# A change to a kernel

A Trainium2 kernel in raw Bass. Each change is traced through the code before it is run; then its result is given, and at the end why.

## The inputs

From the reference program:

~~~python
D_MODEL = 1024
BATCH = 1
SEQ = 512
DEPTH = 2
HEAD_DIM = 64
N_HEADS_A = 8
N_HEADS_B = 8
N_KV_HEADS_B = 2
DILATED_BRANCHES = ((128, 1), (512, 4), (2048, 16))
WINDOW_B = 128
REL_BUCKETS = 32
REL_MAX_DIST = 1024
N_REL_HEADS = N_HEADS_A + N_HEADS_B
D_ATTN_IN = (3 * N_HEADS_A + N_HEADS_B + 2 * N_KV_HEADS_B) * HEAD_DIM
D_ATTN_OUT = (N_HEADS_A + N_HEADS_B) * HEAD_DIM
RWKV_HEAD = 64
RWKV_HEADS = D_MODEL // RWKV_HEAD
DECAY_LORA = 64
AAA_LORA = 64
GATE_LORA = 128
D_FF = 4 * D_MODEL
N_ATTN_LAYERS = (DEPTH + 1) // 2
N_RWKV_LAYERS = DEPTH // 2
NORM_EPS = 1e-6
GN_EPS = 64e-5
NEG_INF = -1e30
F32 = jnp.float32
DEPTH_2 = 1
PLE_DIM = 256
S5_WIDTH = 512
S5_GROUP = 16
S5_GROUPS = S5_WIDTH // S5_GROUP
S5_STATE = 64
S5_DT_MIN = 1e-3
S5_DT_MAX = 1e-1
LRU_WIDTH = 1280
LRU_HEADS = 10
LRU_HEAD_DIM = LRU_WIDTH // LRU_HEADS
LRU_C = 8.0
CONV_WIDTH = 4
IN_COLS = 2 * S5_WIDTH + 2 * LRU_WIDTH + 2 * D_MODEL
_drawn_inputs = setup_inputs
def setup_inputs(seed=0):
    out = dict(first_inputs(seed))
    for name, value in second_inputs(seed + 1).items():
        if name != "x":
            out[name + "_2"] = value
    return out
def setup_inputs(seed=0):
    import zlib
    import numpy as np
    out = dict(_drawn_inputs(seed))
    spreads = {}
    factors = {'attn_sink': 8.0,
     'rk_gn_b': 4.613,
     'rk_w1': 5.709,
     'rk_w2': 6.013,
     's5_a_re_2': 64.0,
     's5_a_im_2': 37.576,
     's5_log_dt_2': 45.056,
     's5_b_re_2': 52.864,
     's5_b_im_2': 54.632,
     's5_c_re_2': 52.768,
     's5_c_im_2': 51.952,
     'conv_b_2': 5.697,
     'lru_b_a_2': 44.761,
     'lru_b_x_2': 8.0,
     'g_post_2': 2.849}
    for name, (base, spread) in spreads.items():
        noise = np.random.default_rng([zlib.crc32(name.encode()), seed]).standard_normal(out[name].shape)
        drawn = base * np.exp(spread * noise) if base else spread * noise
        out[name] = __import__('jax').numpy.asarray(drawn.astype(out[name].dtype))
    for name, factor in factors.items():
        out[name] = (out[name] * factor).astype(out[name].dtype)
    return out
~~~

## The kernel

This version passes the check below. Parts that the changes do not touch are left out, as marked.

~~~python
from contextlib import ExitStack
import numpy as np
import concourse.bass as bass
from concourse import mybir
P = 128
SEQ = 512
D = 1024
DT = D // P
FF = 4 * D
FT = FF // P
HEAD = 64
NORM_EPS = 1e-6
# ... lines 13 to 19 left out
CH = 64
NCH = SEQ // CH
# ... lines 22 to 118 left out
for _name, _n in [("eps", 4), ("mean", 4), ("ident", P), ("head_sum", P), ("center", CH), ("iota", SEQ), ("carry", SEQ),
                  ("eye", CH), ("incl", 2 * CH), ("strict", 2 * CH),
                  ("level", 2 * LEVELS * CH)]:
# ... lines 122 to 124 left out
def constants():
# ... lines 126 to 128 left out
    heads = np.kron(np.eye(P // HEAD), np.ones((HEAD, HEAD)))
    put("mean", np.full((P, 4), 1.0 / D))
    put("head_sum", heads)
    put("ident", np.eye(P))
    put("iota", np.broadcast_to(np.arange(SEQ, dtype=np.float32), (P, SEQ)))
    put("carry", np.broadcast_to(np.arange(SEQ) % CH != 0, (P, SEQ)))
    row, col = np.arange(CH)[:, None], np.arange(CH)[None, :]
# ... lines 136 to 142 left out
    put("eye", both(np.eye(CH)))
    put("center", both(np.eye(HEAD) - 1.0 / HEAD))
# ... lines 145 to 163 left out
def program(nc, t, out):
    ctx = ExitStack()
    with ctx:
        def sb(name, width):
            return ctx.enter_context(nc.sbuf_tensor(name, [P, width], F32))
        sems = {}
        def sem(name):
            if name not in sems:
                sems[name] = ctx.enter_context(nc.semaphore(name))
            return sems[name]
        def rounded(name, buf, width, first=0, dtype=F32R):
# ... lines 175 to 177 left out
        ring_hi = ctx.enter_context(nc.sbuf_tensor("ring_hi", [P, RING * BLOCK + CH], F32R))
        h = sb("h", DT * SEQ)
        u = sb("u", DT * PAD + CH)
# ... lines 181 to 188 left out
        arena = sb("arena", ARENA + CH)
        ps = ctx.enter_context(nc.psum_tensor("ps", [P, 8 * SEQ], F32))
# ... lines 191 to 204 left out
        def bank(b, width=SEQ):
            return ps[:, b * SEQ:b * SEQ + width]
# ... lines 207 to 218 left out
        def const(name, i=0, width=P):
            return consts[:, CONSTS[name] + i * width:CONSTS[name] + (i + 1) * width]
# ... lines 221 to 237 left out
        def of_head(a, e):
            return a[e * HEAD:(e + 1) * HEAD, :]
        def chunks(a):
            return a.rearrange("p (c s) -> p c s", c=NCH)
# ... lines 242 to 245 left out
        def parts(d):
            return ps[:, 4 * d * SEQ:(4 * d + 2) * SEQ].rearrange("p (c x s) -> p c x s", c=NCH, x=2)
        def mask(name, i):
            return const(name, i, CH).unsqueeze(1).to_broadcast([P, NCH, CH])
# ... lines 250 to 252 left out
        def derived(at, n=1):
# ... lines 254 to 288 left out
        vTr = take(DT * SEQ)
# ... lines 290 to 296 left out
        mixes = [mix_r, kTr, mix_k, mix_r, vTr, mix_k]
        mix_parts = {0: (r_mix_hi, r_mix_lo), 2: (k_mix_hi, k_mix_lo)}
        top[0] = pair0
        ring_hi_values = rounded("ring_hi_values", ring_hi, RING * BLOCK + CH, dtype=F32)
        of_u, of_ring, of_ring_hi = [[b[:, n * SEQ:(n + 1) * SEQ] for n in range(RING * BLOCK // SEQ)]
                                     for b in (u, ring, ring_hi_values)]
        over_mixes = [take(SEQ) for _ in range(2 * DT)]
        beside = [take(SEQ) for _ in range((ARENA - top[0]) // SEQ - 1)] + [spare[:, :]]
        FEATURES = ["ka", "be", "ro", "kd", "al", "g"]
        homes = [of_u + of_ring_hi[4:], of_ring_hi[0:4] + over_mixes[0:8]]
        feats = [[{name: home[6 * d + n] for n, name in enumerate(FEATURES)} for d in range(2)] for home in homes]
# ... lines 308 to 322 stand in the diff
        o_sb, dev = beside[2:4], beside[4:6]
        joined = [arena[:, pair0 + (8 + 2 * d) * SEQ:pair0 + (10 + 2 * d) * SEQ].rearrange("p (n s) -> p n s", n=2)
                  for d in range(2)]
        for d in range(2):
            R[d]["Ma"], R[d]["alT"] = over_mixes[8 + 2 * d], over_mixes[9 + 2 * d]
            R[d]["M0"], R[d]["M1"] = [over_mixes[14:16], beside[0:2]][d]
            R[d]["Q"], R[d]["step"], R[d]["S"] = R[d]["Ma"], R[d]["alT"], R[d]["T"]
        v_u = [[sq[:, e * SEQ:(e + 1) * SEQ] for e in range(2)], of_ring[2:4]]
        p_end = [[take(NCH) for _ in range(2)] for _ in range(2)]
# ... lines 332 to 336 left out
        def pair_tile(buf, n):
            return buf[:, bass.ds(n(SEQ), SEQ)]
# ... lines 339 to 373 left out
        def key_width(n):
            first, end = key_blocks(n)
            return (end - first) * P
# ... lines 377 to 394 left out
        def _(sp):
# ... lines 396 to 400 left out
            def stream(first, end):
                b = first
                while b < end:
                    step, m = None, 1
                    while b >= RING and b + RING * (m + 1) <= end:
# ... lines 406 to 492 left out
        def _(pe):
            def dense(name, rhs, steps=1, rhs_ready=None, after=None, lead=None, midway=None):
# ... lines 495 to 498 left out
                def product(i, j, x):
# ... lines 500 to 507 left out
                    if rhs_ready is not None:
# ... lines 509 to 524 left out
                def step(i):
                    first = 0
                    if lead is not None:
# ... lines 528 to 538 left out
                    for j in range(first, per):
                        bank_free(i, j)
                        for x in range(k):
                            if midway is not None and x == k // 2:
# ... lines 543 to 545 left out
                        if after is not None:
# ... lines 547 to 553 left out
            def unit_products(n):
                for _ in range(n):
                    nc.tensor.matmul(bank(4)[:, 0:P], const("ident"), const("ident"), start=True, stop=True)
# ... lines 557 to 561 left out
            def mean_columns(squares, first, last, out=bank(7)):
                for b in range(BLOCKS):
                    mm = nc.tensor.matmul(out[:, b:b + 1], squares[:, b * P:(b + 1) * P], const("mean", 0, 1),
                                          start=first and b == 0, stop=last and b == BLOCKS - 1)
                mm.then_inc(sem("sq_used"), 1)
            def spread_root(n):
                pe.wait_ge(sem("root_inverted"), n + 1)
                for b in range(BLOCKS):
                    mm = nc.tensor.matmul(spread_bank(n)[:, b * P:(b + 1) * P], root_inverse(n)[:, b:b + 1].to_broadcast([P, P]),
                                          const("ident"), start=True, stop=True)
# ... lines 572 to 623 left out
            def scores(m):
                for e in range(2):
# ... lines 626 to 629 left out
                    rows, (first, end) = slice(e * HEAD, (e + 1) * HEAD), key_blocks(n)
                    keys = (i if half == 0 else 4) * SEQ
                    at = (i + 4 * half) * SEQ + qi * P
                    nc.tensor.matmul(bank(score_bank(n), key_width(n)), qT[rows, at:at + P],
                                     kT[rows, keys + first * P:keys + end * P], start=True, stop=True
                                     ).then_inc(sem("s_ready"), 1)
            def turn(n):
# ... lines 637 to 639 left out
                for x in range(key_width(n) // P):
                    tr = nc.tensor.transpose(bank(4 + n % 2)[:, x * P:(x + 1) * P],
                                             p_sb[n % 4][:, SINK_AT + x * P:SINK_AT + (x + 1) * P], const("ident"))
                tr.then_inc(sem("pt_ready"), 1)
            def values(m):
                i, half, qi, _ = unit(2 * m)
                first, end = key_blocks(2 * m)
# ... lines 647 to 650 left out
                for x in range(first, end):
                    for e in range(2):
                        at = x * 640 + (i * P if half == 0 else 512) + e * HEAD
                        mm = nc.tensor.matmul(bank(6 + half)[e * HEAD:(e + 1) * HEAD, qi * P:(qi + 1) * P],
                                              vtok[:, at:at + HEAD],
                                              pt_sb[(2 * m + e) % 4][:, (x - first) * P:(x - first + 1) * P],
                                              start=x == first, stop=x == end - 1)
# ... lines 658 to 708 left out
            def head_norm(x):
# ... lines 710 to 712 left out
                nc.tensor.matmul(bank(4 + x % 2), const("head_sum"), sq[:, x % 2 * SEQ:(x % 2 + 1) * SEQ],
                                 start=True, stop=True).then_inc(sem("kk_summed"), 1)
            def hidden_product(n, step, d, b):
                k = 2 * step + d
                rows = slice(d * HEAD, (d + 1) * HEAD) if step < 2 else slice(0, P)
# ... lines 718 to 735 left out
            for m, (name, _) in enumerate(MIXES):
# ... lines 737 to 754 left out
            def each(out, a, b):
                for c in range(NCH):
                    for e in range(2):
                        rows, at = slice(e * HEAD, (e + 1) * HEAD), slice(c * CH, (c + 1) * CH)
                        mm = nc.tensor.matmul(out[rows, at], a[rows, at], b[rows, at], start=True, stop=True)
                return mm
            def each_turned(out, a, by="eye"):
                for c in range(NCH):
                    for e in range(2):
                        rows, at = slice(e * HEAD, (e + 1) * HEAD), slice(c * CH, (c + 1) * CH)
# ... lines 765 to 795 stand in the diff
                        rows, crossed, at = slice(e * HEAD, (e + 1) * HEAD), slice((1 - e) * HEAD, (2 - e) * HEAD), slice(c * CH, (c + 1) * CH)
                        mm = nc.tensor.matmul(columns_of_level(B[d][rows, at], l, 1 - d), R[d]["TT"][rows, at],
                                              columns_of_level(R[d]["X"][rows, at], l, 1 - d), start=True, stop=True)
                        if c == NCH - 1 and e == 1:
                            mm.then_inc(sem("dt_ready"), 1)
                        mm = nc.tensor.matmul(C[d][crossed, at], R[d]["Ma"][rows, at], v_u[0][e][rows, at], start=True, stop=True)
                mm.then_inc(sem("inner_ready"), 1)
            def stacked_half(parity, d, half):
                F = feats[parity][d]
                for c in range(4 * half, 4 * half + 4):
                    at = slice(c * CH, (c + 1) * CH)
                    for name, crossed in (("ka", False), ("be", True)):
                        for e in range(2):
# ... lines 809 to 815 stand in the diff
                for c in range(NCH):
                    for e in range(2):
                        rows, at = slice(e * HEAD, (e + 1) * HEAD), slice(c * CH, (c + 1) * CH)
                        mm = nc.tensor.matmul(columns_of_level(out[rows, at], l, h), a[rows, at],
                                              columns_of_level(b[rows, at], l, h), start=True, stop=True)
                return mm
            A, B, C, O = [[bank(4 * d + x) for d in range(2)] for x in range(4)]
            def out_variances(n):
                for d in range(2):
                    pe.wait_ge(sem("o_squared"), n(2, d + 1))
                    nc.tensor.matmul(O[d], const("head_sum"), dev[d], start=True, stop=True
                                     ).then_inc(sem("var_ready"), 1)
            def pair(parity, n, prev, nxt):
                F = feats[parity]
                def bonus_quarter(x, q):
                    at = slice(q * P, (q + 1) * P)
                    if q == 0:
                        pe.wait_ge(sem("bonus_terms"), n(2, x + 1))
                        pe.wait_ge(sem("inner_added"), n(6, 3 + x))
                    for e in range(2):
                        rows = slice(e * HEAD, (e + 1) * HEAD)
                        mm = nc.tensor.matmul(C[x][rows, at], const("head_sum")[rows, rows], F[x]["kd"][rows, at], start=True, stop=True)
                    if q == 3:
# ... lines 839 to 863 stand in the diff
                    if nxt and l == 2:
                        pe.wait_ge(sem("z_taken"), nxt(6, 2))
                        for d in range(2):
                            hidden_product(nxt, 1, d, 2)
                    for d in range(2):
                        k = 2 * (l - 1) + d
                        if l > 1:
                            pe.wait_ge(sem("t_turned"), n(8, k - 1))
                        pe.wait_ge(sem("x_taken"), n(10, k + 1))
                        if l < LEVELS - 1:
                            each_half(B[d], R[d]["TT"], R[d]["X"], l, 1 - d).then_inc(sem("dt_ready"), 1)
                        else:
                            pe.wait_ge(sem("turned"), n(4, 4))
# ... lines 877 to 883 left out
                        if prev and l == 1 and d == 1:
                            pe.wait_ge(sem("v_turned"), n(1, 1))
                            pe.wait_ge(sem("inner_taken"), n(6, 2))
                            out_variances(prev)
                        if l == 3:
# ... lines 889 to 892 left out
                            if prev:
                                pe.wait_ge(sem("deviation"), prev(2, d + 1))
                            else:
                                pe.wait_ge(sem("v_turned"), n(1, 1))
                                pe.wait_ge(sem("inner_taken"), n(6, 2))
                            stacked_half(parity, 0, d)
                        if l == 4:
                            pe.wait_ge(sem("masked_v"), n(6, 4))
                            pe.wait_ge(sem("turned"), n(4, 2))
                            stacked_half(parity, 1, d)
                if nxt:
                    pe.wait_ge(sem("turned"), n(4, 4))
# ... lines 905 to 907 left out
                def of_step(j, d):
                    c = j if d == 0 else NCH - 1 - j
                    return c, slice(c * CH, (c + 1) * CH)
                def states_added(d):
                    for j in range(NCH - 1):
                        _, at = of_step(j, d)
                        for e in range(2):
                            mm = nc.tensor.matmul(B[d][e * HEAD:(e + 1) * HEAD, at], F[d][("ka", "be")[e]][:, at], v_u[d][e][:, at],
                                                  start=j == 0, stop=True, skip_group_check=True)
                    mm.then_inc(sem("s_ready_rw"), 1)
                def own_outputs(d):
                    for j in range(NCH):
                        _, at = of_step(j, d)
                        for e in range(2):
                            nc.tensor.matmul(O[d][e * HEAD:(e + 1) * HEAD, at], v_u[d][e][:, at], R[d][("M0", "M1")[e]][:, at],
                                             start=j == 0, stop=True, skip_group_check=True)
                def state_outputs(j, d):
                    _, at = of_step(j, d)
                    for e in range(2):
                        rows = slice(e * HEAD, (e + 1) * HEAD)
                        mm = nc.tensor.matmul(O[d][rows, at], R[d]["S"][rows, at], F[d]["ro"][rows, at],
                                              start=False, stop=True, skip_group_check=True)
                    return mm
                def read_by_outputs(d):
                    for j in range(1, NCH):
                        _, at = of_step(j, d)
                        for e in range(2):
                            rows, crossed = slice(e * HEAD, (e + 1) * HEAD), slice((1 - e) * HEAD, (2 - e) * HEAD)
                            mm = nc.tensor.matmul(A[d][rows, at], R[d]["Q"][crossed, at], R[d][("M0", "M1")[e]][crossed, at],
                                                  start=True, stop=True)
                    mm.then_inc(sem("inner_ready"), 1)
                def step_matrices(d):
                    for j in range(1, NCH - 1):
                        _, at = of_step(j, d)
                        for e in range(2):
                            rows, crossed = slice(e * HEAD, (e + 1) * HEAD), slice((1 - e) * HEAD, (2 - e) * HEAD)
                            mm = nc.tensor.matmul(C[d][rows, at], R[d]["Q"][crossed, at], F[d][("ka", "be")[e]][crossed, at],
                                                  start=True, stop=True)
                    mm.then_inc(sem("inner_ready"), 1)
                for d in range(2):
                    pe.wait_ge(sem("t_updated"), n(10, 2 * (LEVELS - 2) + d + 1))
                    pe.wait_ge(sem("inner_taken"), n(6, 3 + d))
                    for j in range(NCH):
                        c, at = of_step(j, d)
                        for e in range(2):
                            crossed = slice((1 - e) * HEAD, (2 - e) * HEAD)
                            mm = nc.tensor.matmul(ps[crossed, 4 * d * SEQ + c * 2 * CH:4 * d * SEQ + (c + 1) * 2 * CH],
                                                  R[d]["T"][crossed, at], joined[d][crossed, :, at], start=True, stop=True)
                    mm.then_inc(sem("inner_ready"), 1)
                pe.wait_ge(sem("inner_taken"), n(6, 5))
# ... lines 958 to 960 left out
                pe.wait_ge(sem("inner_taken"), n(6, 6))
# ... lines 962 to 970 left out
                for j in range(1, NCH):
                    for d in range(2):
                        _, at = of_step(j, d)
                        pe.wait_ge(sem("state_ready"), n(14, 2 * (j - 1) + d + 1))
                        if j == NCH - 1:
# ... lines 976 to 978 left out
                        for e in range(2):
                            rows = slice(e * HEAD, (e + 1) * HEAD)
                            mm = nc.tensor.matmul(B[d][rows, at], R[d]["step"][rows, at], R[d]["S"][rows, at],
                                                  start=False, stop=True, skip_group_check=True)
                        mm.then_inc(sem("s_ready_rw"), 1)
                    if j == 1:
                        read_by_outputs(1)
                    for d in range(2):
                        if j == 2:
                            pe.wait_ge(sem("inner_added"), n(6, 5 + d))
                        if j > 1:
                            state_outputs(j - 1, d)
# ... lines 991 to 1001 stand in the diff
            def last_outputs(x):
                if x == OUT_SUMS_AT:
                    out_variances(last)
                pe.wait_ge(sem("y_split"), x + 1)
            dense("o", lambda x: (tile(y_hi, x), tile(y_lo, x)), lead=last_outputs, midway=summed_squares(5))
            unit_products(5)
            mean_square(5, DT - 1)
            unit_products(2)
            spread_root(5)
            unit_products(16)
            mlp(1, 6)
            def s5_in(p):
# ... lines 1014 to 1018 left out
                for x in range(2):
                    for j in (2 * p, 2 * p + 1):
                        m, rows = j // 4, slice(j % 4 * 32, j % 4 * 32 + 32)
# ... lines 1022 to 1024 left out
            def s5_out(p):
# ... lines 1026 to 1029 left out
                for n in range(4):
                    for j in (2 * p, 2 * p + 1):
                        rows = slice(j % 4 * 32, j % 4 * 32 + 32)
# ... lines 1033 to 1070 left out
        def _(act):
# ... lines 1072 to 1075 left out
            def split_high(b, i=0, step=0):
                slot = slice(b % RING * BLOCK, (b % RING + 1) * BLOCK)
# ... lines 1078 to 1086 left out
            def load_root():
                nc.scalar.activation(small[:, 56:57], const("eps", 3, 1), ACT.Sqrt)
            def root_mean(n):
# ... lines 1090 to 1092 left out
                nc.scalar.activation(root(n), bank(7)[:, 0:BLOCKS], ACT.Sqrt, bias=const("eps", 0, 1)).then_inc(sem("rms_ready"), 1)
# ... lines 1094 to 1141 left out
            for x in range(DT):
# ... lines 1143 to 1148 left out
                nc.scalar.activation(by_block(tile(qT, x))[:, :, ::-1], by_block(bank((FIRST_TILE["qk"] + x) % 2)), ACT.Copy,
                                     scale=float(HEAD) ** -0.5).then_inc(y_taken, 1)
# ... lines 1151 to 1156 left out
            def exponent(n):
                i, half, qi, e = unit(n)
                r, w = n % 4, key_width(n)
                if half == 0:
                    act.wait_ge(sem("s_biased"), n + 1)
                    lowest, at = small[:, r:r + 1], slice(SINK_AT, SINK_AT + w)
                else:
                    act.wait_ge(sem("max_ready"), i * 8 + n % 8 + 1)
                    act.wait_ge(sem("sink_placed"), 4 * (i + 1))
                    lowest, at = small[:, 4 + r:5 + r], slice(SINK_AT - 1, SINK_AT + w)
# ... lines 1167 to 1170 left out
            def turned(n):
# ... lines 1172 to 1180 left out
            for n in range(UNITS):
                exponent(n)
                if n >= 2:
                    turned(n - 2)
                if n % 8 == 4 and n >= 8:
                    output_high(n // 8 - 1)
            turned(UNITS - 2)
            turned(UNITS - 1)
# ... lines 1189 to 1204 left out
            def mlp(n, first_norm):
# ... lines 1206 to 1218 left out
                for half, part in enumerate("ab"):
# ... lines 1220 to 1281 left out
            def take_split(name, dst, after, beside=None, early=0):
# ... lines 1283 to 1286 left out
                for x in range(DT):
                    if wide <= x < DT - AHEAD:
                        split_high(b0 + x + AHEAD)
                    if after is not None and x >= DT - AHEAD:
                        split_high(FIRST_BLOCK[after] + x + AHEAD - DT)
                    take_tile(name, x, tile(dst, x))
                    if beside is not None:
# ... lines 1294 to 1312 left out
            def feature(n, F, step, d, b=3):
# ... lines 1314 to 1318 left out
                elif step == 1:
                    nc.scalar.activation(F[d]["be"], z, ACT.Sigmoid, bias=pair_col("a0", n, d)
# ... lines 1321 to 1323 left out
            def features(n, F, step, b=3):
                for d in range(2):
                    feature(n, F, step, d, b)
            def decays(n, F, d):
                act.wait_ge(sem("decay_scanned"), n(2, d + 1))
                nc.scalar.activation(F[d]["ka"], F[d]["ro"], ACT.Exp, scale=DECAY).then_inc(sem("decays_ready"), 1)
                act.wait_ge(sem("decays_ready"), n(4, 2 * d + 1))
                nc.scalar.activation(F[d]["ro"], F[d]["ro"], ACT.Exp, scale=-DECAY).then_inc(sem("decays_ready"), 1)
            def take_value(x):
                take_tile("rv", x, tile(vTr, x))
# ... lines 1334 to 1372 left out
            features(first, feats[0], 0)
            features(first, feats[0], 1)
            take_value(6)
            for d in range(2):
                decays(first, feats[0], d)
            features(first, feats[0], 2)
            take_value(7)
            def taken(dst, src, name):
                nc.scalar.activation(dst, src, ACT.Copy).then_inc(sem(name), 1)
            def out_logs(n):
                for d in range(2):
                    act.wait_ge(sem("var_ready"), n(2, d + 1))
                    nc.scalar.activation(dev[d], bank(4 * d + 3), ACT.Ln, scale=1.0 / HEAD, bias=const("eps", 1, 1)
                                         ).then_inc(sem("deviation"), 1)
            def out_inverses(n):
                for d in range(2):
                    act.wait_ge(sem("deviation"), n(2, d + 1))
                    nc.scalar.activation(dev[d], dev[d], ACT.Exp, scale=-0.5).then_inc(sem("deviation_inverse"), 1)
            def y_high(n):
                act.wait_ge(sem("pair_done"), n(1, 1))
                nc.scalar.activation(pair_tile(y_hi, n), pair_tile(rT, n), ACT.Copy).then_inc(sem("y_high"), 1)
            def out_squares(n):
                for d in range(2):
                    act.wait_ge(sem("o_copied"), n(2, d + 1))
# ... lines 1397 to 1410 stand in the diff
                        half, made = [columns_of_level(a, l, 1 - d) for a in (R[d]["X"], bank(4 * d))]
                        taken(half, made, "x_taken")
                    if prev and l == 1:
                        out_squares(prev)
                    if nxt and l == 1:
                        nc.scalar.preload_act_table_set("sigmoid_and_others")
                    if nxt and l <= 2:
                        features(nxt, G, l - 1, 2)
                    if prev and l == 2:
                        nc.scalar.preload_act_table_set("natural_log_exp_and_others")
                        out_logs(prev)
                    if prev and l == 3:
                        out_inverses(prev)
                    if nxt and l == 3:
# ... lines 1425 to 1431 stand in the diff
                for d in range(2):
                    act.wait_ge(sem("inner_ready"), n(8, 1 + d))
                    taken(R[d]["Ma"], bank(4 * d + 2), "inner_taken")
                if nxt:
                    for d in range(2):
                        if prev:
                            act.wait_ge(sem("dir_gated"), prev(2, d + 1))
                        feature(nxt, G, 2, d, 3)
                act.wait_ge(sem("inner_ready"), n(8, 3))
                taken(chunks(R[0]["Q"]), parts(0)[:, :, 1, :], "inner_taken")
                for e in range(2):
                    ins = nc.scalar.activation(of_head(chunks(v_u[0][e]), 1 - e), of_head(parts(0), 1 - e)[:, :, 0, :], ACT.Copy)
                ins.then_inc(sem("inner_taken"), 1)
                for j in range(NCH - 1):
                    for d in range(2):
                        c = j if d == 0 else NCH - 1 - j
                        to = c + 1 if d == 0 else c - 1
                        act.wait_ge(sem("s_ready_rw"), n(14, 2 * j + d + 1))
                        if j == 0:
                            act.wait_ge(sem("p_end_ready"), n(2, d + 1))
                        nc.scalar.activation(R[d]["S"][:, to * CH:(to + 1) * CH], bank(4 * d + 1)[:, c * CH:(c + 1) * CH], ACT.Identity,
                                             scale=p_end[parity][d][:, c:c + 1]).then_inc(sem("state_ready"), 1)
                    if nxt and j == 0:
# ... lines 1455 to 1463 stand in the diff
                    act.wait_ge(sem("pair_done"), n(1))
                for d in range(2):
                    act.wait_ge(sem("o_ready_rw"), n(2, d + 1))
                    taken(o_sb[d], bank(4 * d + 3), "o_copied")
            over_pairs(pair)
            nc.scalar.preload_act_table_set("natural_log_exp_and_others")
            out_squares(last)
            out_logs(last)
            out_inverses(last)
# ... lines 1473 to 1480 left out
            for n, (name, x) in enumerate(IN_TILES):
# ... lines 1482 to 1515 left out
            def decay_rates(first, end):
                for x in range(first, end):
# ... lines 1518 to 1575 left out
        def _(dve):
# ... lines 1577 to 1592 left out
            def pre_norm(n, g, split=None, u_hi=None):
                inverse_root(n)
                dve.wait_ge(sem("rstd_ready"), n + 1)
                for x in range(DT + 2):
                    if x < DT:
                        scaled(g, x, tile(h, x), u_tile(x))
                    if split is not None and x >= 2:
# ... lines 1600 to 1611 left out
            def crossed(n, x):
# ... lines 1613 to 1645 left out
            def split_low(name, x):
                b = FIRST_BLOCK[name] + x
                slot = slice(b % RING * BLOCK, (b % RING + 1) * BLOCK)
# ... lines 1649 to 1652 left out
            def post_norm(n, g, buf=wbuf, split=None):
                inverse_root(n)
                dve.wait_ge(sem("rstd_ready"), n + 1)
                for x in range(DT + 2):
# ... lines 1657 to 1662 left out
                    if split is not None and x >= 2:
# ... lines 1664 to 1692 left out
            for half in range(2):
                at = slice(half * SEQ, (half + 1) * SEQ)
# ... lines 1695 to 1766 left out
            def weights(n):
                r, at = n % 4, slice(SINK_AT, SINK_AT + key_width(n))
# ... lines 1769 to 1787 left out
            def phase(j):
# ... lines 1789 to 1791 left out
                iota = const("iota", 0, SEQ)
# ... lines 1793 to 1798 left out
            def mlp(n, first_norm):
                def evacuate(part, j, i=0):
                    t0, done = FIRST_TILE[f"up{n}{part}"], n * FT + "ab".index(part) * FT // 2
# ... lines 1802 to 1804 left out
                def middle(part, j, i=0):
                    t0, done = FIRST_TILE[f"up{n}{part}"], n * FT + "ab".index(part) * FT // 2
# ... lines 1807 to 1811 left out
                for half, part in enumerate("ab"):
# ... lines 1813 to 1836 left out
                for x in range(DT):
# ... lines 1838 to 1841 left out
                    crossed(first_norm + 1, x)
# ... lines 1843 to 1877 left out
            for m, (_, c) in enumerate(MIXES):
                if m == 0:
                    continue
                for x in range(DT + 1 + 2 * (m == 2)):
# ... lines 1882 to 1889 left out
                    if m == 2 and x in (0, 3, 7, DT + 2):
                        split_low("k", (0, 3, 7, DT + 2).index(x))
# ... lines 1892 to 1904 left out
            def ends(a, d):
                return chunks(a)[:, :, CH - 1] if d == 0 else chunks(a)[:, :, 0]
            def decay_sums(n, F, d):
                r = F[d]
                dve.wait_ge(sem("z_taken"), n(6, 1 + d))
                src, dst = (r["ka"], r["ro"]) if d == 0 else (r["ka"][:, ::-1], r["ro"][:, ::-1])
                V_.tensor_tensor_scan(dst, const("carry", 0, SEQ), src, 0.0, ALU.mult, ALU.add
                                      ).then_inc(sem("decay_scanned"), 1)
            def kd_factor(n, F, d):
                dve.wait_ge(sem("z_taken"), n(6, 3 + d))
                TS(F[d]["kd"], F[d]["be"], pair_col("k_a", n), der[:, bass.ds(n(1, OMKA), 1)], ALU.mult, ALU.add
                   ).then_inc(sem("kd_factor"), 1)
            def decayed_kk(n, F, ends_at, d):
                r = F[d]
                to, at, first = [(slice(1, CH), slice(0, CH - 1), 0), (slice(0, CH - 1), slice(1, CH), CH - 1)][d]
                al, by = chunks(r["al"]), chunks(pair_tile(kk, n))
                dve.wait_ge(sem("decays_ready"), n(4, 2 * (d + 1)))
                V_.tensor_copy(ends_at[d], ends(r["ro"], d)).then_inc(sem("p_end_ready"), 1)
                STT(out=al[:, :, to], in0=chunks(r["ro"])[:, :, at], scalar=-1.0, in1=by[:, :, to],
                    op0=ALU.mult, op1=ALU.mult)
                TS(al[:, :, first], by[:, :, first], -1.0, None, ALU.mult).then_inc(sem("al_ready"), 1)
            def decayed_r(n, F, d):
                dve.wait_ge(sem("p_end_ready"), n(2, d + 1))
                dve.wait_ge(sem("al_ready"), n(2, d + 1))
                TT(F[d]["ro"], F[d]["ro"], pair_tile(rT, n), ALU.mult).then_inc(sem("features_v"), 1)
            def bonus_terms(n, F, d):
                r = F[d]
                dve.wait_ge(sem("features_p"), n(2, d + 1))
# ... lines 1933 to 1939 stand in the diff
                        dve.wait_ge(sem("turned"), n(4, 2 * d + 1))
                    TT(by_banks(R[d][name]), of_stacked(e, 0), incl, ALU.mult).then_inc(sem("masked_v"), 1)
            def out_bonus(n, F, d):
                dve.wait_ge(sem("bonus_ready"), n(2, d + 1))
                TT(F[d]["al"], pair_tile(vTr, n), bank(4 * d + 2), ALU.mult).then_inc(sem("bonus_done"), 1)
            def out_scaled(n, d):
                dve.wait_ge(sem("deviation_inverse"), n(2, d + 1))
                TT(o_sb[d], o_sb[d], dev[d], ALU.mult).then_inc(sem("o_scaled"), 1)
            def out_with_bonus(n, F, d):
                dve.wait_ge(sem("o_scaled"), n(2, d + 1))
                dve.wait_ge(sem("bonus_done"), n(2, d + 1))
                STT(out=o_sb[d], in0=o_sb[d], scalar=pair_col("gn_w", n), in1=F[d]["al"], op0=ALU.mult, op1=ALU.add
# ... lines 1952 to 1954 left out
                STT(out=o_sb[d], in0=o_sb[d], scalar=pair_col("gn_b", n), in1=F[d]["g"], op0=ALU.add, op1=ALU.mult
                    ).then_inc(sem("dir_gated"), 1)
            def out_summed(n):
                dve.wait_ge(sem("dir_gated"), n(2, 2))
                TT(pair_tile(rT, n), o_sb[0], o_sb[1], ALU.add).then_inc(sem("pair_done"), 1)
            def y_low(n):
                dve.wait_ge(sem("y_high"), n(1, 1))
                TT(pair_tile(y_lo, n), pair_tile(rT, n), pair_tile(y_hi, n).bitcast(F32), ALU.subtract
                   ).then_inc(sem("y_split"), 1)
# ... lines 1964 to 1979 stand in the diff
                for l in range(1, LEVELS):
                    for d in range(2):
                        k = 2 * (l - 1) + d
                        dve.wait_ge(sem("dt_ready"), n(10, k + 1))
                        old, new, own = [columns_in_chunks(a, l, 1 - d) for a in
                                         (chunks(R[d]["T"]), chunks(bank(4 * d + 1)), mask("level", (1 - d) * LEVELS + l))]
                        V_.copy_predicated(old, own.bitcast(mybir.dt.int32), new).then_inc(sem("t_updated"), 1)
                        if l < LEVELS - 1:
                            dve.wait_ge(sem("t_updated"), n(10, k + 1))
                            V_.transpose(R[d]["TT"], R[d]["T"]).then_inc(sem("t_turned"), 1)
# ... lines 1990 to 2001 left out
                        if prev and (l, d) == (4, 1):
                            for x in range(2):
                                out_scaled(prev, x)
                            for x in range(2):
                                out_with_bonus(prev, G, x)
# ... lines 2007 to 2009 left out
                        if prev and l == 5:
                            out_gated(prev, G, d)
                dve.wait_ge(sem("inner_ready"), n(8, 4))
                V_.tensor_copy(chunks(R[1]["Q"]), parts(1)[:, :, 1, :]).then_inc(sem("inner_added"), 1)
                for e in range(2):
                    ins = V_.tensor_copy(of_head(chunks(v_u[1][e]), 1 - e), of_head(parts(1), 1 - e)[:, :, 0, :])
                ins.then_inc(sem("inner_added"), 1)
                eye = const("eye", 0, CH).unsqueeze(1).to_broadcast([P, NCH - 2, CH])
                for d in range(2):
                    dve.wait_ge(sem("inner_ready"), n(8, 5 + d))
                    TT(chunks(R[d]["step"])[:, 1:NCH - 1], chunks(bank(4 * d + 2))[:, 1:NCH - 1], eye, ALU.add
                       ).then_inc(sem("inner_added"), 1)
                for d in range(2):
                    dve.wait_ge(sem("inner_ready"), n(8, 7 + d))
                    used = slice(1, NCH) if d == 0 else slice(0, NCH - 1)
                    ro = chunks(F[d]["ro"])[:, used]
                    TT(ro, ro, chunks(bank(4 * d))[:, used], ALU.add).then_inc(sem("inner_added"), 1)
                if prev:
                    out_summed(prev)
                if nxt:
                    decayed_kk(nxt, G, p_end[1 - parity], 0)
                    decayed_r(nxt, G, 0)
                out_bonus(n, F, 0)
                if nxt:
                    decayed_kk(nxt, G, p_end[1 - parity], 1)
                    decayed_r(nxt, G, 1)
                out_bonus(n, F, 1)
                if prev:
                    y_low(prev)
            first, last = (lambda per, c=0: c), (lambda per, c=0: (DT - 1) * per + c)
            for d in range(2):
                decay_sums(first, feats[0], d)
            for d in range(2):
                kd_factor(first, feats[0], d)
            for d in range(2):
                decayed_kk(first, feats[0], p_end[0], d)
            for d in range(2):
                decayed_r(first, feats[0], d)
            over_pairs(pair)
            final = feats[(DT - 1) % 2]
# ... lines 2050 to 2094 left out
            def s5_state(j):
# ... lines 2096 to 2099 left out
                lo, hi = slice(0, SEQ), slice(SEQ, 2 * SEQ)
                drive = ps[:, (2 + 2 * (j % 2)) * SEQ:(4 + 2 * (j % 2)) * SEQ]
# ... lines 2102 to 2195 left out
        def _(pool):
# ... lines 2197 to 2200 left out
            def split_low(b, i=0, step=0):
                slot = slice(b % RING * BLOCK, (b % RING + 1) * BLOCK)
# ... lines 2203 to 2208 left out
            def split_stream(first, end):
                assert (end - first) % RING == 0
                with pool.Fori(0, (end - first) // RING) as i:
# ... lines 2212 to 2229 left out
            def features(n, F, d):
                r = F[d]
                pool.wait_ge(sem("kd_factor"), n(2, d + 1))
                G.tensor_tensor(r["kd"], r["kd"], pair_tile(kTr, n), ALU.mult).then_inc(sem("kd_ready"), 1)
                G.tensor_tensor(r["be"], r["be"], pair_tile(kk, n), ALU.mult).then_inc(sem("rate_kk"), 1)
                pool.wait_ge(sem("decays_ready"), n(4, 2 * (d + 1)))
                pool.wait_ge(sem("rate_kk"), n(2, d + 1))
                G.tensor_tensor(r["be"], r["be"], r["ka"], ALU.mult).then_inc(sem("be_ready"), 1)
# ... lines 2238 to 2240 left out
            def units(d):
                eye = const("eye", 0, CH).unsqueeze(1).to_broadcast([P, NCH, CH])
                G.tensor_copy(chunks(R[d]["TT"]), eye).then_inc(sem("tt_filled"), 1)
            def pair(parity, n, prev, nxt):
# ... lines 2245 to 2248 left out
                if nxt:
                    features(nxt, feats[1 - parity], 0)
# ... lines 2251 to 2253 left out
                    features(nxt, feats[1 - parity], 1)
            pool.wait_ge(sem("more_consts_loaded"), 16)
            for eye in eyes:
                G.tensor_copy(eye, const("eye", 0, CH)).then_inc(sem("pads_zeroed"), 1)
            first = lambda per, c=0: c
            pool.wait_ge(sem("kk_ready"), DT)
            features(first, feats[0], 0)
            features(first, feats[0], 1)
# ... lines 2262 to 2299 left out
def lay_out(**inputs):
# ... lines 2301 to 2303 left out
    na = 8 * HEAD
    order = np.concatenate([np.arange(HEAD) + HEAD * hd for pair in range(4) for hd in (pair, pair + 4)])
# ... lines 2306 to 2308 left out
    both = lambda w: np.concatenate([w[0, 0], w[0, 1]], axis=1)
# ... lines 2310 to 2320 left out
    for n in range(2):
        for part, at in (("a", slice(0, half)), ("b", slice(half, FF))):
# ... lines 2323 to 2332 left out
    for d in range(2):
        half = slice(64 * d, 64 * d + 64)
# ... lines 2335 to 2352 left out
    for g in range(S5G):
        j, n, rows = g // 2, S5N * (g % 2), g * 16 % P
        for x, (b, c) in enumerate([("s5_b_re_2", "s5_c_re_2"), ("s5_b_im_2", "s5_c_im_2")]):
# ... lines 2356 to 2371 left out
~~~

## The check

Each version is built for the chip and then run in the instruction-level simulator with its race detector on. The run must end, and the outputs must be finite and agree with the reference within bounds. A version can fail by a data race, a semaphore race, a deadlock, NaN or inf, wrong values, a read of memory that it has not written, or a refusal by the build. The simulator fills memory that was never written with NaN and refuses most reads of bytes that still belong to an earlier tile. The race detector takes semaphore waits and drains, with what follows from them, as order. Queue order serves between TensorE's matmuls and transposes, except in the row-tile case below; on another engine it does not order a compute instruction's write after an earlier compute instruction's read, whatever the distance. It also counts as data races, when nothing orders them, two engines on one PSUM bank and 32-partition quadrant, reads included; two matmuls from different row tiles of one tiling mode into one bank and quadrant; and two Pool instructions in which different Q7 cores both read or both write the same 16 partitions, the cores being counted from each operand's start partition. A wait on an engine's compute instruction covers its earlier compute instructions. Most reads of SBUF or PSUM bytes last written under another tensor's name are refused, padding included.

## Change 1, to the kernel above

~~~diff
--- before.py
+++ after.py
@@ -308,15 +308,17 @@
         of_windows = [[(name, begin + n * SEQ) for n in range(8)] for name, begin in (("u", 0), ("ring_hi", 0), ("arena", pair0))]
         windows = {"u": (u, DT * PAD + CH), "ring_hi": (ring_hi_values, RING * BLOCK + CH), "arena": (arena, ARENA + CH)}
         eyes = [buf[:, width - CH:width] for buf, width in windows.values()]
-        ro_windows = [[home[6 * d + FEATURES.index("ro")] for d in range(2)]
-                      for home in (of_windows[0] + of_windows[1][4:], of_windows[1][0:4] + of_windows[2])]
-        def ro_and_eye(parity, d, rows, at):
-            name, first = ro_windows[parity][d]
+        feature_windows = [[{name: home[6 * d + n] for n, name in enumerate(FEATURES)} for d in range(2)]
+                           for home in (of_windows[0] + of_windows[1][4:], of_windows[1][0:4] + of_windows[2])]
+        def beside_eye(feature, parity, d, rows, at):
+            name, first = feature_windows[parity][d][feature]
             buf, width = windows[name]
             first += at.start
             return bass.AP(buf, rows.start * width + first, [[width, HEAD], [width - CH - first, 2], [1, CH]])
         def of_stacked(e, x):
             return ps[:, (4 * e + 2) * SEQ:(4 * e + 4) * SEQ].rearrange("p (g c x s) -> p g c x s", g=2, c=4, x=2)[:, :, :, x, :]
+        def of_scored(d, x):
+            return ps[:, 4 * d * SEQ:(4 * d + 2) * SEQ].rearrange("p (c x s) -> p c x s", x=2, s=CH)[:, :, x, :]
         def by_banks(a):
             return a.rearrange("p (g c s) -> p g c s", g=2, c=4)
         R = [{"T": over_mixes[12 + d], "L": of_ring[4 + d], "X": of_ring[6 + d], "TT": of_ring[d]} for d in range(2)]
@@ -765,31 +767,23 @@
                         mm = nc.tensor.matmul(out[rows, at], a[rows, at], const(by, 0, CH)[rows, :],
                                               start=True, stop=True)
                 return mm
-            def each_scored(d, F):
+            def joint_scores(parity, d, v=None):
+                F = feats[parity][d]
                 for c in range(NCH):
                     for e in range(2):
                         rows, crossed, at = slice(e * HEAD, (e + 1) * HEAD), slice((1 - e) * HEAD, (2 - e) * HEAD), slice(c * CH, (c + 1) * CH)
-                        chain = nc.tensor.matmul(B[d][crossed, at], F["al"][rows, at], F["be"][rows, at], start=True, stop=True)
+                        first = 4 * d * SEQ + c * 2 * CH
+                        chain = nc.tensor.matmul(ps[crossed, first:first + 2 * CH], F["al"][rows, at],
+                                                 beside_eye("be", parity, d, rows, at), start=True, stop=True)
                         if c == NCH - 1 and e == 1:
                             chain.then_inc(sem("scores_ready"), 1)
                         direct = nc.tensor.matmul(C[d][rows, at], F["ka"][rows, at], F["al"][rows, at], start=True, stop=True)
-                direct.then_inc(sem("scores_ready"), 1)
-            def turned_al(F, first, end):
-                for c in range(first, end):
-                    for e in range(2):
-                        rows, crossed, at = slice(e * HEAD, (e + 1) * HEAD), slice((1 - e) * HEAD, (2 - e) * HEAD), slice(c * CH, (c + 1) * CH)
-                        mm = nc.tensor.matmul(A[0][crossed, at], F["al"][rows, at], const("eye", 0, CH)[rows, :], start=True, stop=True)
-                if end == NCH:
-                    mm.then_inc(sem("scores_ready"), 1)
-            def turned_al_and_v(F, v):
-                for c in range(NCH):
-                    for e in range(2):
-                        rows, crossed, at = slice(e * HEAD, (e + 1) * HEAD), slice((1 - e) * HEAD, (2 - e) * HEAD), slice(c * CH, (c + 1) * CH)
-                        mm = nc.tensor.matmul(O[0][rows, at], v[rows, at], const("center", 0, CH)[rows, :], start=True, stop=True)
                         if c == NCH - 1 and e == 1:
-                            mm.then_inc(sem("scores_ready"), 1)
-                        mm = nc.tensor.matmul(O[1][crossed, at], F["al"][rows, at], const("eye", 0, CH)[rows, :], start=True, stop=True)
-                mm.then_inc(sem("scores_ready"), 1)
+                            direct.then_inc(sem("scores_ready"), 1)
+                        if v is not None:
+                            turned = nc.tensor.matmul(O[0][rows, at], v[rows, at], const("center", 0, CH)[rows, :], start=True, stop=True)
+                if v is not None:
+                    turned.then_inc(sem("scores_ready"), 1)
             def last_half(d, l):
                 for c in range(NCH):
                     for e in range(2):
@@ -809,7 +803,7 @@
                             rows, to = slice(e * HEAD, (e + 1) * HEAD), 1 - e if crossed else e
                             first = (4 * e + 2 + half) * SEQ + c % 4 * 2 * CH
                             mm = nc.tensor.matmul(ps[to * HEAD:(to + 1) * HEAD, first:first + 2 * CH], F[name][rows, at],
-                                                  ro_and_eye(parity, d, rows, at), start=True, stop=True)
+                                                  beside_eye("ro", parity, d, rows, at), start=True, stop=True)
                 if half:
                     mm.then_inc(sem("scores_ready"), 1)
             def each_half(out, a, b, l, h):
@@ -839,25 +833,21 @@
                         mm.then_inc(sem("bonus_ready"), 1)
                 if not prev:
                     pe.wait_ge(sem("z_taken"), n(6, 6))
-                    pe.wait_ge(sem("al_ready"), n(2, 1))
-                    turned_al(F[0], 0, NCH)
                 for d in range(2):
                     if prev:
                         pe.wait_ge(sem("bonus_done"), prev(2, d + 1))
+                    if prev and d == 1:
+                        pe.wait_ge(sem("o_copied"), prev(2, 1))
                     pe.wait_ge(sem("features_v"), n(2, d + 1))
                     pe.wait_ge(sem("features_p"), n(2, d + 1))
-                    each_scored(d, F[d])
-                if prev:
-                    pe.wait_ge(sem("o_copied"), prev(2, 2))
-                turned_al_and_v(F[1], pair_tile(vTr, n))
+                    joint_scores(parity, d, pair_tile(vTr, n) if d == 1 else None)
                 for l in range(1, LEVELS):
                     for d in range(2):
                         k = 2 * (l - 1) + d
                         if l == 1:
                             pe.wait_ge(sem("l_copied"), n(2, d + 1))
                             pe.wait_ge(sem("t_started"), n(2, d + 1))
-                            if d == 0:
-                                pe.wait_ge(sem("inner_taken"), n(6, 1))
+                            pe.wait_ge(sem("inner_taken"), n(6, d + 1))
                         else:
                             pe.wait_ge(sem("t_updated"), n(10, k - 1))
                         each(A[d], R[d]["L"], R[d]["T"]).then_inc(sem("x_ready"), 1)
@@ -991,11 +981,6 @@
                     if j < 5:
                         bonus_quarter((j - 1) // 2, 2 * ((j - 1) % 2))
                         bonus_quarter((j - 1) // 2, 2 * ((j - 1) % 2) + 1)
-                    if nxt and j == 5:
-                        pe.wait_ge(sem("al_ready"), nxt(2, 1))
-                        turned_al(feats[1 - parity][0], 0, 3)
-                    if nxt and j == 6:
-                        turned_al(feats[1 - parity][0], 3, NCH)
                 for d in range(2):
                     state_outputs(NCH - 1, d).then_inc(sem("o_ready_rw"), 1)
             over_pairs(pair)
@@ -1397,14 +1382,10 @@
                     nc.scalar.activation(dev[d], o_sb[d], ACT.Square).then_inc(sem("o_squared"), 1)
             def pair(parity, n, prev, nxt):
                 F, G = feats[parity], feats[1 - parity]
-                if not prev:
-                    act.wait_ge(sem("scores_ready"), n(9, 1))
-                    taken(R[0]["alT"], bank(0), "inner_taken")
                 for d in range(2):
                     act.wait_ge(sem("tt_started"), n(2, d + 1))
-                    taken(R[d]["L"], bank(4 * d + 1), "l_copied")
-                act.wait_ge(sem("scores_ready"), n(9, 7))
-                taken(R[1]["alT"], bank(7), "inner_taken")
+                    taken(chunks(R[d]["L"]), of_scored(d, 0), "l_copied")
+                    taken(chunks(R[d]["alT"]), of_scored(d, 1), "inner_taken")
                 for l in range(1, LEVELS):
                     for d in range(2):
                         act.wait_ge(sem("x_ready"), n(10, 2 * (l - 1) + d + 1))
@@ -1425,7 +1406,7 @@
                         decays(nxt, G, 0)
                     if l in (3, 4):
                         d = l - 3
-                        act.wait_ge(sem("scores_ready"), n(9, 8 + d))
+                        act.wait_ge(sem("scores_ready"), n(7, 6 + d))
                         taken(by_banks(F[d]["be"]), of_stacked(1, 1), "turned")
                         act.wait_ge(sem("masked_v"), n(6, 3 + 2 * d))
                         taken(by_banks(F[d]["ka"]), of_stacked(0, 1), "turned")
@@ -1455,9 +1436,6 @@
                         decays(nxt, G, 1)
                     if prev and j == 3:
                         y_high(prev)
-                    if nxt and j == NCH - 2:
-                        act.wait_ge(sem("scores_ready"), nxt(9, 1))
-                        taken(R[0]["alT"], bank(0), "inner_taken")
                     if not nxt and j in (4, 5):
                         split_high(FIRST_BLOCK["o"] + j - 4)
                 if prev:
@@ -1933,7 +1911,7 @@
                 STT(out=r["kd"], in0=r["kd"], scalar=pair_col("r_k", n), in1=pair_tile(rT, n), op0=ALU.mult,
                     op1=ALU.mult).then_inc(sem("bonus_terms"), 1)
             def masked_outputs(n, d):
-                dve.wait_ge(sem("scores_ready"), n(9, 8 + d))
+                dve.wait_ge(sem("scores_ready"), n(7, 6 + d))
                 incl = const("incl", d, CH).unsqueeze(1).unsqueeze(1).to_broadcast([P, 2, 4, CH])
                 for e, name in enumerate(("M0", "M1")):
                     if e == 1:
@@ -1964,16 +1942,16 @@
             def pair(parity, n, prev, nxt):
                 F, G = feats[parity], feats[1 - parity]
                 for d in range(2):
-                    dve.wait_ge(sem("scores_ready"), n(9, 2 * d + 2))
+                    dve.wait_ge(sem("scores_ready"), n(7, 2 * d + 1))
                     dve.wait_ge(sem("tt_filled"), n(2, d + 1))
                     V_.copy_predicated(chunks(R[d]["TT"]), mask("level", d * LEVELS).bitcast(mybir.dt.int32),
-                                       chunks(bank(4 * d + 1))).then_inc(sem("tt_started"), 1)
+                                       of_scored(d, 0)).then_inc(sem("tt_started"), 1)
                     dve.wait_ge(sem("tt_started"), n(2, d + 1))
                     V_.transpose(R[d]["T"], R[d]["TT"]).then_inc(sem("t_started"), 1)
                 for d in range(2):
-                    dve.wait_ge(sem("scores_ready"), n(9, 2 * d + 3))
+                    dve.wait_ge(sem("scores_ready"), n(7, 2 * d + 2))
                     TT(chunks(R[d]["Ma"]), chunks(bank(4 * d + 2)), mask("strict", d), ALU.mult).then_inc(sem("masked_v"), 1)
-                dve.wait_ge(sem("scores_ready"), n(9, 6))
+                dve.wait_ge(sem("scores_ready"), n(7, 5))
                 for e in range(2):
                     ins = V_.tensor_copy(of_head(v_u[0][e], e), of_head(bank(3), e))
                 ins.then_inc(sem("v_turned"), 1)
~~~

### Trace

1. Hunks in order.
- Setup: `ro_windows` becomes `feature_windows`, `ro_and_eye` becomes `beside_eye(feature, ...)`, and `of_scored(d, x)` views banks 4d and 4d+1.
- PE helpers: `each_scored`, `turned_al` and `turned_al_and_v` become `joint_scores`, writing banks 4d, 4d+1, 4d+2 and, for v, bank 3.
- `stacked_half`: renamed operand.
- PE `pair`: the waits `al_ready n(2,1)` and `o_copied prev(2,2)` go, `o_copied prev(2,1)` arrives, and the `inner_taken` wait becomes n(6, d+1). The early turn at j = 5, 6 and its `al_ready` wait go.
- ACT: L and alT come from `of_scored`. The waits `scores_ready` n(9,1), n(9,7) and nxt(9,1) go.
- ACT and DVE: `scores_ready` goes from 9 to 7 per pair.

2. Does `beside_eye("be", ...)` name the same bytes as `F["be"]`? The index in FEATURES is 1. Parity 0: home[1] is u window 1 and home[7] is u window 7, matching `of_u`. Parity 1: home[1] is ring_hi window 1. home[7] is arena window 3, at pair0 + 3*SEQ, matching `over_mixes[3]` of `of_ring_hi[0:4] + over_mixes[0:8]`. The buffer is `ring_hi_values`, the name through which the feature is written. The AP has 64 partitions from rows.start, then steps `width - CH - first` to the eye, inside the row. The step is at most 512 elements larger than for ro in the arena (window 3 against 4). Whether it fits 16 bits needs ARENA, which is left out; SBUF holds about 53248 fp32 per partition and u, h and the rings take much of that, so the added 512 gives no ground for a refusal.

3. Are the eye columns written before PE's first read, now earlier than `stacked_half`? Pool runs `G.tensor_copy(eye, const("eye", 0, CH))` three times, then `features(first, ...)`. PE waits `features_p` n(2,d+1) before each `joint_scores`. That increment's line is left out, but it belongs to the Pool features, and a wait on Pool's later instruction covers the eyes.

4. Layout. Chunk c of d=0 writes columns 128c to 128c+128: c=0..3 in bank 0, c=4..7 in bank 1. c=3 ends at 512, so no matmul crosses a bank. The product is al^T·[be | I]: x=0 is the old B block, x=1 is the old turned al, both on `crossed` rows, as before. `of_scored` has 1024/128 = 8 chunks of 64, agreeing with `chunks(R[d]["TT"])` and the mask. DVE reads one PSUM tensor, as fp32. Each matmul is complete with start=True, so cleared bits harm nothing.

5. Row tiles. chain: e=0 goes from rows 0-63 to quadrants 2,3; e=1 from 64-127 to quadrants 0,1. direct and v go e to e, in other banks. No bank and quadrant gets two row tiles in this routine. Later `each(A[d], ...)` goes e to e into bank 4d, the opposite mapping; the waits `l_copied` and `inner_taken` n(6,d+1) stand between, ordering both.

6. Counts of `scores_ready`. d=0: chain 1, direct 2. d=1: chain 3, direct 4, turned 5. `stacked_half` increments when half is 1, for d=0 then 1: 6, 7. DVE waits 1, 3 (2d+1), then 2, 4 (2d+2), then 5, then 6+d; ACT waits 6+d. Pair 1 starts at 7 and its first wait is 8; the last pair ends at 56. All match.

7. Counts of `inner_taken`: alT twice (1, 2), Ma twice (3, 4), Q (5), v_u (6). PE's waits 3+d, 5 and 6 keep their meaning. The copy for the next pair at j = NCH-2 is gone, and the next pair makes it itself: still six.

8. May PE overwrite bank 0 or 4 while its last reader runs? The last reader is DVE's `TT(ro, ro, chunks(bank(4 * d))...)`. The next pair's `features_v` comes from `decayed_r`, later on DVE, and PE waits for it. Banks 1 and 5: ACT's last S copy is `state_ready` 14, which PE awaited at j=7 (2*6+1+1 = 14). Banks 2 and 6: `bonus_done`. Bank 3: `o_copied` prev(2,1), placed before d=1, where v is turned.

9. Bank 7 no longer has a wait for `o_copied` 2 at the head. Its next writer, if prev, is `out_variances(prev)`, waiting `o_squared`. The squares follow both o copies on ACT, so even `o_squared` 1 covers bank 7's copy. With no prev, bank 7 is first touched by `hidden_product` for the features (where the left-out lines place it) or `stacked_half`; `z_taken` n(6,6) covers the preamble.

10. First pair. take_value(7) reads one of banks 0 or 1 after the sixth `z_taken`. The old code wrote bank 0 after `al_ready` and bank 1 after `features_v` 1 and `features_p` 1. Now bank 0 comes under that same, later gate, so bank 0 has gained order. vTr is read after the same waits as before. Bank 4 is written earlier than before (formerly at l=1). `head_norm` alternates banks 4 and 5; the bank 5 tile is the last (x=7), and `kk_ready` DT, which Pool awaits before its features, covers both. The intermediate readers are left out.

11. Removed `al_ready`. The first read of al is now in `joint_scores` after `features_v` n(2,d+1); `decayed_r` itself waits `al_ready` n(2,d+1) and `decayed_kk` precedes it on DVE. Covered.

12. Engine conflicts in the new reads. DVE reads banks 0,1 at `scores_ready` 1 while PE writes bank 2, then 4,5,6,3. ACT reads 0,1 only after `tt_started` 1, while DVE goes to SBUF and banks 4,5. ACT's 4,5 waits `tt_started` 2; DVE is then on 2, 6 and 3. PE writes bank 0 after `l_copied` 1 and `inner_taken` 1, and bank 1 at `each_half` after `x_taken`, later on ACT. No shared bank.

13. SBUF reuse. ACT writes alT, which was `step` of the previous pair: PE's last reads precede chain in PE order, DVE waits on chain, ACT waits on `tt_started`. DVE's own write of step is earlier than `tt_started`. L follows the same path. `be` is overwritten by "turned" only after `scores_ready` 6+d, later than the chain read.

14. Cycles? PE needs `features_v` and `features_p`, made in the previous pair from decays that ACT issues before its end, and `o_copied` 1, which needs `o_ready_rw` 1, already issued by PE. DVE's `features_v` work needs nothing from the removed turn. ACT at the head needs DVE, which needs only chain and `tt_filled`. Pool's waits in front of `units` are left out. No circle in the printed lines.

15. Weighing. The riskiest new accesses are chain's write into banks 0 and 4 beside DVE's reads of the previous pair, closed by `pe.wait_ge(sem("features_v"), n(2, d + 1))`, and the earlier eye read, closed by `features_p`. What remains is any untouched line still counting nine per pair, and the arena step. The forecast is a pass.

Verdict before the run: it passes the check (chance of passing: 86 in 100).

### Result

The version passed the check. It also gave the right result on a Trainium2 chip.

## Why change 1 passed

A near version failed with a data race:

~~~text
PsumBankConflict: PSUM bank conflict (core 0): DVE READ(ps) and the earlier Activation READ(ps) both use PSUM bank 4, partitions 0-31, and nothing orders them: the earlier instruction is Activation instruction #530 and engine DVE is only synchronized with Activation instructions through #527.
Prior Instruction I-16217 : ACT Activation wait:S[scores_ready]>=3 out=[dt.float32@arena_set+24832:[[30864, 128], [1, 512]]] in=[dt.float32@ps_set+2112:[[4096, 128], [128, 8], [1, 64]], 0, 1, 0] func=ActivationFunctionType.Copy  update:S[inner_taken]++1
[cut]
~~~

From that version to this one:

~~~diff
--- before.py
+++ after.py
@@ -1383,11 +1383,8 @@
             def pair(parity, n, prev, nxt):
                 F, G = feats[parity], feats[1 - parity]
-                act.wait_ge(sem("tt_started"), n(2, 1))
-                taken(chunks(R[0]["L"]), of_scored(0, 0), "l_copied")
                 for d in range(2):
-                    act.wait_ge(sem("scores_ready"), n(7, 2 * d + 1))
+                    act.wait_ge(sem("tt_started"), n(2, d + 1))
+                    taken(chunks(R[d]["L"]), of_scored(d, 0), "l_copied")
                     taken(chunks(R[d]["alT"]), of_scored(d, 1), "inner_taken")
-                act.wait_ge(sem("tt_started"), n(2, 2))
-                taken(chunks(R[1]["L"]), of_scored(1, 0), "l_copied")
                 for l in range(1, LEVELS):
                     for d in range(2):
~~~

The weak place is the shared banks. `joint_scores` puts both products of one matmul in banks 4d and 4d+1: `of_scored(d, 0)` for the chain block, `of_scored(d, 1)` for the turned `al`. DVE's `copy_predicated` reads the first, and ACT reads both, in all quadrants. The columns are disjoint, but the check and the PSUM skill page count two engines on one bank and quadrant, reads included.

`act.wait_ge(sem("tt_started"), n(2, d + 1))` keeps it right. The semaphore is raised by the `copy_predicated` itself, so both ACT copies start after DVE's read. DVE then works on SBUF or on banks 4 and 5, later on 2, 6 and 3.

The near version waited only for `scores_ready` before the `alT` copy. For d = 0 an earlier `tt_started` wait still covered it. For d = 1 the copy carried `S[scores_ready]>=3`, the value on which DVE's read also starts. The message's offset 2112 is 4 * 512 + 64: bank 4, second block. Its DVE partner is likely the d = 1 `copy_predicated`.

Before the change, `alT` came from banks 0 and 7 while DVE read banks 1 and 5, so a `scores_ready` wait was enough there.

The trace in hindsight. The forecast was right. Step 12 decided it: ACT reads banks 0 and 1 after `tt_started` 1, and 4 and 5 after `tt_started` 2, behind DVE's read. Step 15 ranked other accesses as riskiest, though the near run shows this pair is the one a single wait protects.

Recounted: 2 + 3 + 2 = 7 increments of `scores_ready` per pair, 56 over eight; six of `inner_taken`; `state_ready` reaches 14.

Steps 3, 10 and 14 rested partly on left-out lines: the `features_p` increment, the preamble's bank readers, Pool's waits before `units`. The pass finds no fault there. Step 2 left the arena step open; the message gives a row of 30864 elements, so the eye step is below 32768.

To carry over. When two results that different engines read are merged into one PSUM bank and 32-partition quadrant, check that each later reader waits for the other engine's completed read, and not only for the matmul that filled the bank, even if the columns are disjoint.
